# A change to a kernel

A Trainium2 kernel in Tile. Each change is traced through the code before it is run; then its result is given, and at the end why.

## The inputs

From the reference program:

~~~python
D_MODEL = 1024
BATCH = 1
SEQ = 512
DEPTH = 2
HEAD_DIM = 64
D_FF = 2816
ROPE_THETA = 10000.0
NORM_EPS = 1e-6
NEG_INF = -1e30
A_HEADS = 4
A_VDIM = 2 * HEAD_DIM
A_OUT = A_HEADS * A_VDIM
A_QBLOCK = 128
A_SIZES = (2 * A_HEADS * HEAD_DIM, 2 * A_HEADS * HEAD_DIM, A_OUT)
A_COLS = sum(A_SIZES)
B_HEADS = 8
B_DIM = B_HEADS * HEAD_DIM
B_W_RANK = 64
B_A_RANK = 64
B_G_RANK = 128
B_GN_EPS = 64e-5
B_SIZES = (B_DIM, B_DIM, B_DIM, B_W_RANK, B_A_RANK, B_G_RANK)
B_COLS = sum(B_SIZES)
AB_COLS = A_COLS + B_COLS
C_HEADS = 8
C_KV_GROUPS = 2
C_HPG = C_HEADS // C_KV_GROUPS
C_OUT = C_HEADS * HEAD_DIM
C_KVW = C_KV_GROUPS * HEAD_DIM
CMP_BLOCK = 32
CMP_STRIDE = 16
CMP_HIDDEN = 256
SLC_BLOCK = 64
N_SELECT = 16
WINDOW = 512
C_QBLOCK = 64
FORCE_BONUS = 1e4
C_SIZES = (C_OUT, C_KVW, C_KVW, C_KVW, C_KVW, C_KVW, C_KVW, 3 * C_HEADS)
C_COLS = sum(C_SIZES)
D_HEADS = 4
D_QK = 64
D_V = 128
D_OUT = D_HEADS * D_V
D_CHUNK = 64
D_CONV = 4
D_COLS = sum(D_SIZES)
~~~

The reference program's inputs, by name, type and shape:

~~~text
x: float32 [1, 512, 1024]
ffa_norm: float32 [2, 1024]
ffa_gate: float32 [2, 1024, 2816]
ffa_up: float32 [2, 1024, 2816]
ffa_down: float32 [2, 2816, 1024]
mix_norm: float32 [2, 1024]
ffb_norm: float32 [2, 1024]
ffb_gate: float32 [2, 1024, 2816]
ffb_up: float32 [2, 1024, 2816]
ffb_down: float32 [2, 2816, 1024]
ab_w_in: float32 [1, 1024, 3328]
ab_w_out: float32 [1, 1024, 1024]
diff_lam: float32 [1, 4, 64]
diff_subln: float32 [1, 128]
rwkv_mu: float32 [1, 1792]
rwkv_w0: float32 [1, 512]
rwkv_w2: float32 [1, 64, 512]
rwkv_a0: float32 [1, 512]
rwkv_a2: float32 [1, 64, 512]
rwkv_g2: float32 [1, 128, 512]
rwkv_kk: float32 [1, 512]
rwkv_ka: float32 [1, 512]
rwkv_rk: float32 [1, 8, 64]
rwkv_lnw: float32 [1, 512]
rwkv_lnb: float32 [1, 512]
cd_w_in: float32 [1, 1024, 2848]
cd_w_out: float32 [1, 1024, 1024]
nsa_pe_k: float32 [1, 32, 64]
nsa_w1_k: float32 [1, 2048, 256]
nsa_w2_k: float32 [1, 256, 64]
nsa_pe_v: float32 [1, 32, 64]
nsa_w1_v: float32 [1, 2048, 256]
nsa_w2_v: float32 [1, 256, 64]
mlstm_conv_w: float32 [1, 4, 512]
mlstm_conv_b: float32 [1, 512]
mlstm_ig_b: float32 [1, 4]
mlstm_fg_b: float32 [1, 4]
mlstm_norm: float32 [1, 512]
final_norm: float32 [1024]
~~~

## The kernel

This version passes the check below. Parts that the changes do not touch are left out, as marked.

~~~python
import math
from contextlib import ExitStack, contextmanager
import numpy as np
import concourse.bass as bass
import concourse.tile as tile
from concourse import mybir
F32 = mybir.dt.float32
FR = mybir.dt.float32r
BF = mybir.dt.bfloat16
AF = mybir.ActivationFunctionType
ALU = mybir.AluOpType
AX = mybir.AxisListType
P = 128
T = 512
NT = T // P
D = 1024
KD = D // P
DFF = 2816
NF = DFF // P
HF = NF // 2
EPS = 1e-6
NEG = -1e30
LC = 64
NCH = T // LC
EH = math.exp(-0.5)
N_CMP = 31
LEVELS = (2, 4, 8, 16)
def _rope(pos):
    inv = (10000.0 ** (-np.arange(0, 64, 2, dtype=np.float32) / 64)).astype(np.float32)
    ang = np.asarray(pos, np.float32)[:, None] * inv[None, :]
    ang = np.concatenate([ang, ang], axis=-1).astype(np.float32)
    sgn = np.concatenate([-np.ones(32, np.float32), np.ones(32, np.float32)])
    cos, sin = np.cos(ang).T, np.sin(ang).T
    return np.tile(cos, (2, 1)), np.tile(sin, (2, 1)), np.tile(sin * sgn[:, None], (2, 1))
def _pack(parts):
    cols, at = [], {}
    n = 0
    for name, a in parts:
        a = np.asarray(a, np.float32).reshape(P, -1)
        at[name] = (n, a.shape[1])
        n += a.shape[1]
        cols.append(a)
    return np.ascontiguousarray(np.concatenate(cols, axis=1)), at
def _constants():
    p = np.arange(P)
    c128 = np.arange(P)
    s, t = (p % LC)[:, None], np.arange(LC)[None, :]
    main = [
        ("ident", np.eye(P)),
        ("ones", np.ones((P, P))),
        ("causal", np.where(c128[None, :] <= p[:, None], 0.0, NEG)),
        ("causal_t", np.where(p[:, None] <= c128[None, :], 0.0, NEG)),
    ]
    cos, sin, sins = _rope(np.arange(T))
    rope = [("cos", cos), ("sin", sins)]
    rwkv = [
# ... lines 57 to 61 left out
        ("reset", np.tile((np.arange(T) % LC != 0), (P, 1))),
# ... lines 63 to 73 left out
    ]
    return {"main": _pack(main), "rope": _pack(rope), "rwkv": _pack(rwkv), "nsa": _pack(nsa)}
CONST = _constants()
HALF = (slice(0, 64), slice(64, 128))
LAM0 = 0.8 - 0.6 * math.exp(-0.3 * 0)
H64 = lambda ap: ap.rearrange("p (c t) -> p c t", t=LC)
BUFS = {
# ... lines 81 to 88 left out
AHEAD = {"inv": 500, "chain": 1000}
# ... lines 90 to 97 left out
class Trunk:
    def __init__(self, ctx, tc, a):
        self.tc, self.nc, self.a = tc, tc.nc, a
        nc = self.nc
        pool = lambda name, bufs, **kw: ctx.enter_context(tc.tile_pool(name=name, bufs=bufs, **kw))
        self.cp = pool("cp", 1)
        self.xp = pool("xp", KD)
        self.xwp = pool("xwp", KD)
        self.raw = pool("raw", BUFS["raw"])
        self.wsp = pool("wsp", BUFS["wsp"])
        self.tmp = pool("tmp", BUFS["tmp"])
        self.ps = None
        self.x, self.vecs = [None] * KD, {}
        self.xw = [None] * KD
        self.rstd = None
        self.table, self.looked_up = None, []
        arr, at = CONST["main"]
        main = self.cp.tile([P, arr.shape[1]], F32, name="c_main")
        self.main = lambda name: main[:, at[name][0]:at[name][0] + P]
        self.ident, self.ones, self.causal_t = self.main("ident"), self.main("ones"), self.main("causal_t")
        self.load_main = lambda c0, c1: nc.sync.dma_start(main[:, c0:c1], a["c_main"][:, c0:c1])
        self.eps = self.cp.tile([P, 1], F32, name="eps")
        nc.vector.memset(self.eps, EPS)
        self.identb = self.cp.tile([P, P], BF, name="identb")
        self.causal = self.cp.tile([P, 2 * P], BF, name="causal")
    @contextmanager
    def phase(self, name, **banks):
        with self.tc.tile_pool(name=name, bufs=1, reuse_waits="tile") as pool, \
                self.tc.tile_pool(name=name + "_ps", bufs=1, space=bass.MemoryType.PSUM, reuse_waits="tile") as ps:
            self.pool, self.ps, self.banks = pool, ps, banks
            yield pool
    def psum(self, tag="mm"):
        return self.ps.tile([P, T], F32, name="ps", tag="ps_" + tag, bufs=self.banks[tag])
    def temp(self):
        return self.tmp.tile([P, T], F32, name="t", tag="t")
    def tile(self, name, shape=(P, T), dt=F32):
        return self.pool.tile(list(shape), dt, name=name, bufs=BUFS.get(name, 1))
    def behind(self, ins, before):
        for b in before:
            self.tc.add_manual_dep(ins.ins, b.ins.name, mybir.DependencyInfo(
                mybir.DependencyClass.NoSync, mybir.DependencyReason.DATA), reason="table")
        return ins
    def act(self, *args, **kw):
        ins = self.nc.scalar.activation(*args, **kw)
        if self.table is not None:
            self.behind(ins, [self.table])
        self.looked_up.append(ins)
    def use_table(self, name):
        load = self.nc.scalar.preload_act_table_set(name)
        self.table = self.behind(load, self.looked_up)
        self.looked_up = []
    def log_exp_table(self):
        self.use_table("natural_log_exp_and_others")
    def load_const(self, pool, name):
        arr, at = CONST[name]
        t = pool.tile([P, arr.shape[1]], F32, name=f"c_{name}")
        self.nc.sync.dma_start(t, self.a[f"c_{name}"])
        return {k: t[:, o:o + n] for k, (o, n) in at.items()}, at
    def load_vectors(self, rows, dma):
        nc = self.nc
        total = sum(n for _, _, n in rows)
        vr = self.temp()[:, :P]
        n0 = 0
        for name, src, n in rows:
            dma(vr[n0:n0 + n, :], src)
            n0 += n
        p = self.psum()
        nc.tensor.transpose(p[:, :total], vr[:total, :], self.ident[:total, :total])
        vecs = self.cp.tile([P, total], F32, name="vecs_" + rows[0][0])
        nc.vector.tensor_copy(vecs, p[:, :total])
        n0 = 0
        for name, _, n in rows:
            self.vecs[name] = vecs[:, n0:n0 + n]
            n0 += n
    def late_vectors(self):
        a = self.a
        self.load_vectors([
            ("mix", a["mix_norm"].rearrange("l (r p) -> (l r) p", p=P), 16),
            ("ffb", a["ffb_norm"].rearrange("l (r p) -> (l r) p", p=P), 16),
            ("subln", a["diff_subln"], 1),
            ("mu", a["rwkv_mu"][0].rearrange("(r p) -> r p", p=P), 14),
            ("w0", a["rwkv_w0"][0].rearrange("(r p) -> r p", p=P), 4),
            ("a0", a["rwkv_a0"][0].rearrange("(r p) -> r p", p=P), 4),
            ("kk", a["rwkv_kk"][0].rearrange("(r p) -> r p", p=P), 4),
            ("ka", a["rwkv_ka"][0].rearrange("(r p) -> r p", p=P), 4),
            ("rk", a["rwkv_rk"][0].rearrange("(r h) p -> r (h p)", h=2), 4),
            ("lnw", a["rwkv_lnw"][0].rearrange("(r p) -> r p", p=P), 4),
            ("lnb", a["rwkv_lnb"][0].rearrange("(r p) -> r p", p=P), 4),
            ("cw", a["mlstm_conv_w"][0].rearrange("j (r p) -> (j r) p", p=P), 16),
            ("cb", a["mlstm_conv_b"][0].rearrange("(r p) -> r p", p=P), 4),
            ("mn", a["mlstm_norm"][0].rearrange("(r p) -> r p", p=P), 4),
        ], self.nc.gpsimd.dma_start)
    def vec(self, name, i):
        return self.vecs[name][:, i:i + 1]
    def mm3(self, out, w, x, start, stop):
        mm = self.nc.tensor.matmul
        mm(out, w[0], x[0], start=start, stop=False)
        mm(out, w[0], x[1], start=False, stop=False)
        mm(out, w[1], x[0], start=False, stop=stop)
    def weights(self, srcs, shape):
        nc = self.nc
        n = shape[0] * shape[1]
        view = lambda t: t[:, :n].rearrange("p (k c) -> p k c", k=shape[0])
        raw = self.raw.tile([P, D], F32, name="wraw")
        if sum(src.shape[-1] for _, src in srcs) < shape[1]:
            nc.gpsimd.memset(raw, 0.0)
        for c, src in srcs:
            nc.sync.dma_start(view(raw)[:, :, c:c + src.shape[-1]], src)
        hi = self.wsp.tile([P, D], FR, name="whi")
        lo = self.wsp.tile([P, D], FR, name="wlo")
        nc.scalar.activation(hi[:, :n], raw[:, :n], AF.Copy)
        nc.vector.tensor_sub(lo[:, :n], raw[:, :n], hi[:, :n].bitcast(F32))
        return view(hi), view(lo)
    def column_weights(self, w, *cols):
        if len(cols) == 1 and isinstance(cols[0], int):
            cols = ((0, cols[0], P),)
        return self.weights([(o, w[:, c:c + n].rearrange("(k p) c -> p k c", p=P)) for o, c, n in cols], (KD, P))
    def split_x(self, src, k, scale=None):
        nc = self.nc
        hi = self.xwp.tile([P, T], FR, name="xhi", tag="xhi")
        lo = self.xwp.tile([P, T], FR, name="xlo", tag="xlo")
        if scale is None:
            nc.scalar.activation(hi, src, AF.Copy)
            nc.vector.tensor_sub(lo, src, hi.bitcast(F32))
        else:
            nc.scalar.activation(hi, src, AF.Copy, scale=scale)
            nc.vector.scalar_tensor_tensor(lo, src, scale, hi.bitcast(F32), op0=ALU.mult, op1=ALU.subtract)
        return hi, lo
    def set_x(self, k, xt, norm=None):
        nc = self.nc
        self.x[k] = xt
        if norm is not None:
            self.xw[k] = self.split_x(xt, k, norm(k))
        sq = self.temp()
        nc.scalar.activation(sq, xt, AF.Square)
        if k == 0:
            self.acc = sq
        else:
            nc.vector.tensor_add(self.acc, self.acc, sq)
        if k == KD - 1 and norm is not None:
            p = self.psum()
            nc.tensor.matmul(p, self.ones, self.acc, start=True, stop=True)
            self.set_rstd(p)
    def set_rstd(self, p):
        nc = self.nc
        s = self.temp()
        self.act(s, p, AF.Sqrt, bias=self.eps, scale=1.0 / D)
        self.rstd = self.cp.tile([P, T], F32, name="rstd")
        nc.vector.reciprocal(self.rstd, s)
    def load_x(self, norm):
        nc, a = self.nc, self.a
        with self.phase("start", mm=8):
            self.load_main(0, P)
            xs = [self.tile("xi", (P, D)) for t in range(NT)]
            nc.sync.dma_start(xs[0], a["x"][0, :P, :])
            self.load_vectors([("ffa", a["ffa_norm"].rearrange("l (r p) -> (l r) p", p=P), 16)], nc.sync.dma_start)
            for t in range(1, NT):
                nc.sync.dma_start(xs[t], a["x"][0, t * P:(t + 1) * P, :])
            for k in range(KD):
                p = self.psum()
                for t in range(NT):
                    nc.tensor.transpose(p[:, t * P:(t + 1) * P], xs[t][:, k * P:(k + 1) * P], self.ident)
                self.x[k] = self.xp.tile([P, T], F32, name="x")
                nc.vector.tensor_copy(self.x[k], p)
                self.xw[k] = self.split_x(self.x[k], k, norm(k))
            self.load_main(P, 4 * P)
            nc.vector.tensor_copy(self.identb, self.ident)
            nc.vector.memset(self.causal[:, :P], 0.0)
            nc.vector.tensor_copy(self.causal[:, P:], self.main("causal"))
            p = self.psum()
            for k in range(KD):
                sq = self.temp()
                nc.scalar.activation(sq, self.x[k], AF.Square)
                nc.tensor.matmul(p, self.ones, sq, start=k == 0, stop=k == KD - 1)
            self.set_rstd(p)
    def ffn(self, wg, wu, wd, norm):
        nc = self.nc
        with self.phase("ffn", mm=8):
            if "mix" not in self.vecs:
                self.late_vectors()
            for half in range(2):
                hs = []
                for i in range(HF):
                    ft = half * HF + i
                    ws = [self.column_weights(w, ft * P) for w in (wg, wu)]
                    pg, pu = self.psum(), self.psum()
                    cut = KD - 1 if ft == 0 else KD
                    for k0, k1 in ((0, cut), (cut, KD)):
                        for p, w in zip((pg, pu), ws):
                            for k in range(k0, k1):
                                self.mm3(p, (w[0][:, k], w[1][:, k]), self.xw[k], k == 0, k == KD - 1)
                    g = self.tile("g")
                    nc.vector.tensor_mul(g, pg, self.rstd)
                    self.act(g, g, AF.Silu)
                    u = self.tile("u")
                    nc.vector.tensor_mul(u, pu, self.rstd)
                    nc.vector.tensor_mul(u, u, g)
                    hi, lo = self.tile("hhi", dt=FR), self.tile("hlo", dt=FR)
                    nc.scalar.activation(hi, u, AF.Copy)
                    nc.vector.tensor_sub(lo, u, hi.bitcast(F32))
                    hs.append((hi, lo))
                for dp in range(0, KD, 2):
                    pd = [self.psum(), self.psum()]
                    for i0 in range(0, HF, 4):
                        n = min(4, HF - i0)
                        r0 = (half * HF + i0) * P
                        w = self.weights([(0, wd[r0:r0 + n * P, dp * P:dp * P + 256].rearrange(
                            "(k p) c -> p k c", p=P))], (n, 256))
                        for j, p in enumerate(pd):
                            for i in range(n):
                                self.mm3(p, (w[0][:, i, j * P:j * P + P], w[1][:, i, j * P:j * P + P]), hs[i0 + i],
                                         i0 + i == 0, i0 + i == HF - 1)
                    for j, p in enumerate(pd):
                        x = self.x[dp + j]
                        nc.vector.scalar_tensor_tensor(x, p, 0.5, x, op0=ALU.mult, op1=ALU.add)
                        if half:
                            self.set_x(dp + j, x, norm)
    def project(self, *cols):
        w = self.column_weights(self.w_in, *cols)
        p = self.psum("mm")
        for k in range(KD):
            self.mm3(p, (w[0][:, k], w[1][:, k]), self.xw[k], k == 0, k == KD - 1)
        return p
    def scaled(self, name, *cols, scale=None):
        p = self.project(*cols)
        t = self.tile(name) if name else self.temp()
        if scale is None:
            self.nc.vector.tensor_mul(t, p, self.rstd)
        else:
            self.nc.vector.scalar_tensor_tensor(t, p, scale, self.rstd, op0=ALU.mult, op1=ALU.mult)
        return t
    def out_project(self, w, rows, outs, last, norm):
        nc = self.nc
        os_, ws = [], []
        ohi = self.wsp.tile([P, D], FR, name="whi")
        olo = self.wsp.tile([P, D], FR, name="wlo")
        for i, (r, o) in enumerate(zip(rows, outs)):
            hi, lo = ohi[:, i * T:(i + 1) * T], olo[:, i * T:(i + 1) * T]
            nc.scalar.activation(hi, o, AF.Copy)
            nc.vector.tensor_sub(lo, o, hi.bitcast(F32))
            os_.append((hi, lo))
            ws.append(self.weights([(0, w[r * P:(r + 1) * P, :].rearrange("p (k c) -> p k c", k=KD))], (KD, P)))
        for d in range(KD):
            p = self.psum("mm")
            for i, (ow, w_) in enumerate(zip(os_, ws)):
                self.mm3(p, (w_[0][:, d], w_[1][:, d]), ow, i == 0, i == len(rows) - 1)
            x = self.x[d]
            nc.vector.tensor_add(x, x, p)
            if last:
                self.set_x(d, x, norm)
    def rope(self, t, out_name, temp):
        nc = self.nc
        sw = self.tile(temp) if temp else self.temp()
        for b in range(4):
            nc.sync.dma_start(sw[b * 32:b * 32 + 32, :], t[(b ^ 1) * 32:(b ^ 1) * 32 + 32, :])
        out = self.tile(out_name)
        nc.vector.tensor_mul(sw, sw, self.trig["sin"])
        nc.vector.tensor_mul(out, t, self.trig["cos"])
        nc.vector.tensor_add(out, out, sw)
        return out
    def to_tokens(self, t, out, stream, rows=P):
        nc = self.nc
        p = self.psum(stream)
        for i in range(NT):
            nc.tensor.transpose(p[:, i * rows:(i + 1) * rows], t[:rows, i * P:(i + 1) * P], self.ident[:rows, :rows])
        nc.scalar.activation(out, p[:, :NT * rows].rearrange("p (a b) -> p a b", b=rows), AF.Copy)
        return out
    def to_columns(self, toks, stream):
        p = self.psum(stream)
        for i, t in enumerate(toks):
            self.nc.tensor.transpose(p[:, i * P:(i + 1) * P], t, self.ident)
        return p
    def softmax_rows(self, qs, k, i, z):
        nc = self.nc
        n, G = (i + 1) * P, len(qs)
        s = self.psum("s")
        if i < 2:
            nc.tensor.matmul(s[:, :G * n], self.identb, self.causal[:, None, 2 * P - n:].to_broadcast([P, G, n]),
                             start=True, stop=False)
            for j, q in enumerate(qs):
                nc.tensor.matmul(s[:, j * n:(j + 1) * n], q[:, i * P:n], k[:, :n], start=False, stop=j == G - 1)
        else:
            nc.tensor.matmul(s[:, :n], qs[0][:, i * P:n], k[:, :n], start=True, stop=False)
            nc.tensor.matmul(s[:, i * P:n], self.identb, self.causal[:, P:], start=False, stop=True)
        m = self.tile("sm_m", (P, 4))
        nc.vector.tensor_reduce(m[:, :G], s[:, :G * n].rearrange("p (h t) -> p h t", t=n), AX.X, ALU.max, negate=True)
        e = self.tile("sm_e")
        for j in range(G):
            self.act(e[:, j * n:(j + 1) * n], s[:, j * n:(j + 1) * n], AF.Exp, bias=m[:, j:j + 1], accum_out=z[:, j:j + 1])
        return e
    def transpose_rows(self, e, n, stream):
        nc = self.nc
        p = self.psum(stream)
        for j in range(n):
            nc.tensor.transpose(p[:, j * P:(j + 1) * P], e[:, j * P:(j + 1) * P], self.ident)
        t = self.tile("smT", (P, NT, P))
        nc.vector.tensor_copy(t[:, :n, :].rearrange("p a b -> p (a b)"), p[:, :n * P])
        return t
    def mix0(self, norm):
        a = self.a
        self.w_in, w_out = a["ab_w_in"][0], a["ab_w_out"][0]
        with self.phase("m0", **BANKS0):
            self.k0, _ = self.load_const(self.pool, "rwkv")
            self.trig, _ = self.load_const(self.pool, "rope")
            R, Dh, ob, oa = {}, {}, {}, {}
            self.diff_lambda()
            low = self.rwkv_low()
            for step, i in ORDER0:
                if step == "in":
                    R[i] = self.rwkv_in(i)
                elif step == "prep":
                    for _ in self.rwkv_prep(i, R[i], low):
                        pass
                elif step == "inv":
                    more = self.rwkv_prep(i + 1, R[i + 1], low) if i < 3 else iter(())
                    with self.tc.high_priority(AHEAD["inv"]):
                        for _ in self.rwkv_inverse(R[i]):
                            next(more, None)
                        for _ in more:
                            pass
                elif step == "chain":
                    with self.tc.high_priority(AHEAD["chain"]):
# ... lines 420 to 424 left out
                else:
                    self.out_project(w_out, (i, 4 + i), (oa[i], ob[i]), i == 3, norm)
    def shifted(self, c0, row, name):
        nc = self.nc
        p = self.project(c0)
        pr = self.tile("pr", (P, T + 1))
        nc.vector.memset(pr[:, 0:1], 0.0)
        nc.vector.tensor_mul(pr[:, 1:], p, self.rstd)
        t = self.temp()
        nc.scalar.activation(t, pr[:, :T], AF.Copy, scale=self.vec("mu", row))
        out = self.tile(name)
        nc.vector.scalar_tensor_tensor(out, pr[:, 1:], self.mu1[:, row:row + 1], t, op0=ALU.mult, op1=ALU.add)
        return out
    def rwkv_low(self):
        nc = self.nc
        self.mu1 = self.tile("mu1", (P, 14))
        nc.vector.tensor_scalar(self.mu1, self.vecs["mu"], -1.0, 1.0, op0=ALU.mult, op1=ALU.add)
        self.gneps = self.tile("gneps", (P, 2))
        nc.vector.memset(self.gneps[:, 0:1], 64e-5)
        nc.vector.memset(self.gneps[:, 1:2], 1e-12)
        wa = self.shifted(6 * T, 12, "wa")
        gl = self.shifted(6 * T + P, 13, "gl")
        self.act(wa[:64, :], wa[:64, :], AF.Tanh)
        self.act(gl, gl, AF.Sigmoid)
        return wa, gl
    def rwkv_in(self, hp):
        return {"in": [self.shifted((3 + i) * T + hp * P, 4 * i + hp, "rkv") for i in range(3)]}
    def rwkv_prep(self, hp, R, low):
        nc = self.nc
        mm = nc.tensor.matmul
        K0 = self.k0
        wa, gl = low
        cs = slice(hp * P, (hp + 1) * P)
        r, k, v = R["in"]
        wag = R["wag"] = self.tile("wag", (P, 2, P))
# ... lines 460 to 462 left out
        p = self.psum("pi")
        mm(p, wag[:64, 0, :], wa[:64, :], start=True, stop=True)
        sig = self.tile("tr")
        self.act(sig, p, AF.Sigmoid, bias=self.vec("w0", hp))
        p = self.psum("pi")
        mm(p, wag[64:, 0, :], wa[64:, :], start=True, stop=True)
        av = self.tile("tr")
        self.act(av, p, AF.Sigmoid, bias=self.vec("a0", hp))
        yield
        self.log_exp_table()
        s = self.tile("tr")
        nc.vector.tensor_tensor_scan(s, K0["reset"], sig, 0.0, ALU.mult, ALU.add)
        end = H64(s)[:, :, LC - 1:LC]
        pc = R["pc"] = self.tile("pc", (P, NCH))
        self.act(pc, end.rearrange("p c o -> p (c o)"), AF.Exp, scale=-EH)
        d = self.tile("tr")
        nc.vector.tensor_sub(H64(d), H64(s), end.to_broadcast([P, NCH, LC]))
        AR = R["AR"] = self.tile("AR", (P, NCH, P))
        BK = R["BK"] = self.tile("BK", (P, NCH, P))
        e = self.tile("tr")
# ... lines 483 to 487 left out
        sq = self.tile("tr")
        nc.scalar.activation(sq, k, AF.Square, scale=self.vec("kk", hp))
        p = self.psum("pi")
        mm(p, K0["blk"], sq, start=True, stop=True)
        yield
        self.act(sq, p, AF.Ln, bias=self.gneps[:, 1:2])
        self.act(sq, sq, AF.Exp, scale=-0.5)
        nc.vector.scalar_tensor_tensor(sq, k, self.vec("kk", hp), sq, op0=ALU.mult, op1=ALU.mult)
        nc.vector.scalar_tensor_tensor(AR[:, :, :LC], H64(sq), -1.0, H64(sig), op0=ALU.mult, op1=ALU.mult)
        nc.vector.tensor_mul(sq, sq, av)
        for j, h in enumerate(HALF):
            nc.vector.tensor_mul(BK[h, :, 64 * j:64 * j + 64], H64(sq)[h], H64(d)[h])
        nc.vector.tensor_scalar(av, av, 1.0, self.vec("ka", hp), op0=ALU.subtract, op1=ALU.mult)
        nc.vector.scalar_tensor_tensor(k, av, 1.0, k, op0=ALU.add, op1=ALU.mult)
# ... lines 502 to 505 left out
        p = self.psum("pi")
        mm(p, K0["blk"], r, start=True, stop=True)
        bonus = R["bonus"] = self.tile("bonus")
        nc.vector.tensor_mul(bonus, p, v)
    def rwkv_inverse(self, R):
        nc = self.nc
        mm = nc.tensor.matmul
        K0 = self.k0
        AR, BK = R["AR"], R["BK"]
# ... lines 515 to 518 left out
        for j, h in enumerate(HALF):
            Sa.append(self.tile(f"Sa{j}", square))
            Sr.append(self.tile(f"Sr{j}", square))
            for q in range(2):
                p = self.psum("pi")
                for c in range(4):
                    mm(p[:, c * P:(c + 1) * P], BK[h, 4 * q + c, :], AR[h, 4 * q + c, :], start=True, stop=True)
                for i, t in enumerate((Sa[j], Sr[j])):
                    nc.vector.tensor_mul(t[:, 4 * q:4 * q + 4, :],
                                         p.rearrange("p (c x) -> p c x", x=P)[:, :, i * LC:(i + 1) * LC],
                                         K0["score"][:, i * LC:(i + 1) * LC][:, None, :].to_broadcast([P, 4, LC]))
        A, X, Y = [self.tile(n, square) for n in "AXY"]
# ... lines 531 to 535 left out
        def products(lhs, rhs):
            p = self.psum("pi")
            for c in range(NCH):
                for h in HALF:
                    mm(p[h, c * LC:(c + 1) * LC], lhs[h, c, :], rhs[h, c, :], start=True, stop=True)
            return H64(p)
        for li in range(len(LEVELS)):
            yield
            p = products(A, X)
            W = self.tile("W", square)
            nc.vector.tensor_mul(W, p, bc(K0["lev"][:, li * LC:(li + 1) * LC]))
            p = products(Y, W)
            X2, Y2 = self.tile("X", square), self.tile("Y", square)
            nc.vector.tensor_add(X2, X, p)
            nc.vector.transpose(flat(Y2), flat(X2))
            X, Y = X2, Y2
# ... lines 552 to 554 left out
        Q = self.tile("Q", (P, NCH, 32))
        p = self.psum("pi")
        for c in range(NCH):
            for j in range(2):
                mm(p[hi[j], c * 32:(c + 1) * 32], Sa[j][lo[j], c, 32:], Y[lo[j], c, :32], start=True, stop=True)
        nc.vector.tensor_copy(Q[hi[0]], half(p, hi[0]))
        nc.scalar.activation(Q[hi[1]], half(p, hi[1]), AF.Copy)
        p = self.psum("pi")
        for c in range(NCH):
            for j in range(2):
                mm(p[lo[j], c * 32:(c + 1) * 32], Q[hi[j], c, :], X[hi[j], c, 32:], start=True, stop=True)
        nc.vector.tensor_copy(X[lo[0], :, 32:], half(p, lo[0]))
        nc.scalar.activation(X[lo[1], :, 32:], half(p, lo[1]), AF.Copy)
        R["X"] = X
    def rwkv_chain(self, hp, R, low):
        nc = self.nc
        mm = nc.tensor.matmul
        K0 = self.k0
        wa, gl = low
        AR, BK, Sa, Sr, X, pc = R["AR"], R["BK"], R["Sa"], R["Sr"], R["X"], R["pc"]
        v = R["in"][2]
        BT = self.tile("BT", (P, NCH, P))
        for q in range(2):
            p = self.psum("pc")
            for c in range(4):
                nc.tensor.transpose(p[:, c * P:(c + 1) * P], BK[:, 4 * q + c, :], self.ident)
            nc.scalar.activation(BT[:, 4 * q:4 * q + 4, :].rearrange("p c x -> p (c x)"), p, AF.Copy)
        UV = self.tile("UV", (P, NCH, P))
        vs = self.tile("tg").rearrange("p (m o t) -> p m o t", o=2, t=LC)
        v4 = v.rearrange("p (m o t) -> p m o t", o=2, t=LC)
        for o_ in range(2):
            nc.scalar.activation(vs[:, :, o_, :], v4[:, :, 1 - o_, :], AF.Copy)
        for w_, src in ((0, v), (1, vs.rearrange("p m o t -> p (m o t)"))):
            p = self.psum("pc")
            for m in range(4):
                nc.tensor.transpose(p[:, m * P:(m + 1) * P], src[:, m * P:(m + 1) * P], self.ident)
            p4 = p.rearrange("p (m x) -> p m x", x=P)
            UVm = UV.rearrange("p (m o) x -> p m o x", o=2)
            nc.vector.tensor_copy(UVm[64:, :, 1 - w_, :64], p4[64:, :, :64])
            nc.scalar.activation(UVm[:64, :, w_, 64:], p4[:64, :, 64:], AF.Copy)
        p = self.psum("pc")
        for c in range(NCH):
            for j, h in enumerate(HALF):
                kr = HALF[1 - j]
                mm(p[h, c * LC:(c + 1) * LC], Sa[j][kr, c, :], UV[kr, c, 64 * j:64 * j + 64], start=True, stop=True)
        BV = self.tile("BV")
        nc.scalar.activation(BV, p, AF.Copy)
        py = self.psum("py")
        S = S2 = None
        for c in range(NCH):
            w1 = BV[:, c * LC:(c + 1) * LC]
            if S is not None:
                pw = self.psum("pc")
                for j, h in enumerate(HALF):
                    mm(pw[h, :64], AR[h, c, :LC], S[h, :], start=True, stop=True)
                w2 = self.tile("w1", (P, LC))
                nc.vector.tensor_add(w2, pw[:, :64], w1)
                w1 = w2
            pu = self.psum("pc")
            for j, h in enumerate(HALF):
                mm(pu[h, :64], X[h, c, :], w1[h, :], start=True, stop=True)
            nc.vector.tensor_copy(UV[:64, c, :64], pu[:64, :64])
            nc.scalar.activation(UV[64:, c, 64:], pu[64:, :64], AF.Copy)
            if c < NCH - 1:
                ps = self.psum("pc")
                for j, h in enumerate(HALF):
                    mm(ps[h, :64], BT[:, c, 64 * j:64 * j + 64], UV[:, c, 64 * j:64 * j + 64], start=True, stop=True)
                S2 = self.tile("S", (P, LC))
                decay = pc[:, c + 1:c + 2]
                if S is None:
                    nc.vector.tensor_scalar(S2, ps[:, :64], decay, None, op0=ALU.mult)
                else:
                    sd = self.tile("Sq", (P, LC))
                    nc.scalar.activation(sd, S, AF.Copy, scale=decay)
                    nc.vector.scalar_tensor_tensor(S2, ps[:, :64], decay, sd, op0=ALU.mult, op1=ALU.add)
            for j, h in enumerate(HALF):
                mm(py[h, c * LC:(c + 1) * LC], UV[:, c, 64 * j:64 * j + 64], Sr[j][:, c, :], start=True, stop=S is None)
                if S is not None:
                    mm(py[h, c * LC:(c + 1) * LC], S[h, :], AR[h, c, LC:], start=False, stop=True)
            S = S2
        y, q = self.tile("tg"), self.tile("tg")
        nc.scalar.activation(y, py, AF.Copy)
        p = self.psum("pc")
        mm(p, K0["blk"], y, start=True, stop=True)
        nc.vector.scalar_tensor_tensor(y, p, -1.0 / 64, y, op0=ALU.mult, op1=ALU.add)
        nc.scalar.activation(q, y, AF.Square)
        p = self.psum("pc")
        mm(p, K0["blk"], q, start=True, stop=True)
        self.act(q, p, AF.Ln, bias=self.gneps[:, 0:1], scale=1.0 / 64)
        self.act(q, q, AF.Exp, scale=-0.5)
        nc.vector.scalar_tensor_tensor(y, y, self.vec("lnw", hp), q, op0=ALU.mult, op1=ALU.mult)
        nc.vector.scalar_tensor_tensor(y, y, self.vec("lnb", hp), R["bonus"], op0=ALU.add, op1=ALU.add)
        p = self.psum("pc")
        mm(p, R["wag"][:, 1, :], gl, start=True, stop=True)
        out = self.tile("ob")
        nc.vector.tensor_mul(out, p, y)
        return out
    def diff_lambda(self):
        nc, a = self.nc, self.a
        lm = self.temp()[:, :256].rearrange("p (j d) -> p j d", d=64)
        nc.sync.dma_start(lm, a["diff_lam"].rearrange("o j d -> o (j d)").to_broadcast([P, 256]).rearrange(
            "p (j d) -> p j d", d=64))
        ls = self.tile("ls", (P, 2))
# ... lines 658 to 660 left out
        self.nlam = self.tile("nlam", (P, 1))
        nc.vector.tensor_sub(self.nlam, ls[:, 1:2], ls[:, 0:1])
        nc.vector.tensor_scalar(self.nlam, self.nlam, -LAM0, None, op0=ALU.add)
        self.sub8 = self.tile("sub8", (P, 1))
        nc.vector.tensor_scalar(self.sub8, self.vec("subln", 0), 1.0 - LAM0, None, op0=ALU.mult)
    def diff_in(self, h):
        q = self.rope(self.scaled(None, h * P, scale=0.125), "qk", None)
        k = self.rope(self.scaled(None, T + h * P), "qk", None)
        v = self.to_tokens(self.scaled(None, 2 * T + h * P), self.tile("vtok", (P, NT, P)), "s")
        return q, k, v
    def diff_attend(self, q, k, v):
        nc = self.nc
        mm = nc.tensor.matmul
        on = self.tile("on", (P, NT, P))
        for i in range(NT):
            n = (i + 1) * P
            z = self.tile("z", (P, 2))
# ... lines 678 to 687 left out
            ss = self.tile("ss", (P, 1))
            junk = self.tile("junk", (P, P))
            nc.scalar.activation(junk, po[:, :P], AF.Square, accum_out=ss)
            self.act(ss, ss, AF.Ln, bias=self.eps, scale=1.0 / P)
            self.act(ss, ss, AF.Exp, scale=-0.5)
            nc.vector.tensor_scalar(on[:, i, :], po[:, :P], ss, None, op0=ALU.mult)
        p = self.to_columns([on[:, i, :] for i in range(NT)], "s")
        out = self.tile("oa")
        nc.vector.tensor_scalar(out, p, self.sub8, None, op0=ALU.mult)
        return out
    def mix1(self, norm):
        a = self.a
        self.w_in, w_out = a["cd_w_in"][0], a["cd_w_out"][0]
        with self.phase("m1", **BANKS1):
# ... lines 702 to 704 left out
            for step, i in ORDER1:
# ... lines 706 to 710 left out
                elif step == "v":
                    N["v", i] = self.to_tokens(self.scaled(None, (896, 1152)[i]), self.tile("nv", (P, NT, P)), "t")
# ... lines 713 to 738 left out
                elif step == "outm":
                    self.out_project(w_out, (4 + i, 5 + i), (om[i], om[i + 1]), False, norm)
                else:
                    self.out_project(w_out, (i, i + 1), (self.nsa_columns(N["on"], k) for k in (i, i + 1)), i == 2, norm)
    def mix1_gates(self):
        nc, a = self.nc, self.a
        g = self.scaled(None, (0, 1280, 24), (32, 2328, 4), (64, 2332, 4))
        bias = self.tile("gbias", (P, 1))
# ... lines 747 to 749 left out
        gt = self.to_tokens(g, self.tile("gt", (P, NT, 24)), "s", rows=24)
        li, lf = self.temp()[:4, :], self.temp()[:4, :]
        y, b = self.tile("pm")[:4, :], self.tile("dm")[:4, :]
        m = self.tile("fm", (4, T))
# ... lines 754 to 765 left out
        ccol = self.to_tokens(li, self.tile("ccol", (P, NT, 4)), "s", rows=4)
        mcol = self.to_tokens(b, self.tile("mcol", (P, NT, 4)), "s", rows=4)
        self.act(mcol, mcol, AF.Exp, scale=-1.0)
        return gt, m, ccol, mcol
    def mlstm_in(self, i):
        nc = self.nc
        p = self.project(1304 + i * P)
        pr = self.tile("cpr", (P, T + 3))
        nc.vector.memset(pr[:, :3], 0.0)
        nc.vector.tensor_mul(pr[:, 3:], p, self.rstd)
        t = self.tile("mqk")
        nc.scalar.activation(t, pr[:, :T], AF.Identity, scale=self.vec("cw", i), bias=self.vec("cb", i))
        for j in range(1, 4):
            nc.vector.scalar_tensor_tensor(t, pr[:, j:j + T], self.vec("cw", 4 * j + i), t, op0=ALU.mult, op1=ALU.add)
        return t
    def mlstm_values(self, h):
        v = self.scaled(None, 1816 + h * P)
        vt = self.tile("mvt", (P, NT, P + 1))
        self.nc.vector.memset(vt[:, :, P:], 1.0)
        self.to_tokens(v, vt[:, :, :P], "ms")
        return vt
    def mlstm_head(self, h, gates, qk, vt, og):
        nc = self.nc
        mm = nc.tensor.matmul
        _, m, ccol, mcol = gates
        rows = HALF[h % 2]
        q, k = qk[h // 2][rows], qk[2 + h // 2][rows]
        p = self.psum("ms")
        mm(p, self.ident[:4, h:h + 1].to_broadcast([4, P]), m, start=True, stop=True)
        pm = self.tile("pm")
        nc.scalar.activation(pm, p, AF.Copy)
        dm = self.tile("dm")
        nc.vector.tensor_sub(dm.rearrange("p (a b) -> p a b", b=P), pm.rearrange("p (a b) -> p a b", b=P),
                             self.causal_t[:, None, :].to_broadcast([P, NT, P]))
        ws = []
        for r in range(NT):
            s0 = r * P
            w = self.tile("mw")
# ... lines 804 to 807 left out
            p = self.psum("ms")
            mm(p[:, s0:], k[:, s0:s0 + P], q[:, s0:], start=True, stop=True)
            nc.vector.scalar_tensor_tensor(w[:, s0:], p[:, s0:], 0.125, w[:, s0:], op0=ALU.mult, op1=ALU.mult)
            ws.append(w)
        hn = self.tile("hn", (P, NT, P))
        z = self.tile("mz", (P, 2, NT))
        for s in range(NT):
# ... lines 815 to 822 left out
            junk = self.tile("junk", (P, P))
            nc.scalar.activation(junk, hn[:, s, :], AF.Square, accum_out=z[:, 1, s:s + 1])
        self.act(z[:, 1, :], z[:, 1, :], AF.Ln, bias=self.eps, scale=1.0 / P)
        self.act(z[:, 1, :], z[:, 1, :], AF.Exp, scale=-0.5)
        nc.vector.tensor_mul(hn, hn, z[:, 1, :][:, :, None].to_broadcast([P, NT, P]))
        p = self.to_columns([hn[:, s, :] for s in range(NT)], "ms")
        out = self.tile("om")
        nc.vector.scalar_tensor_tensor(out, p, self.vec("mn", h), og, op0=ALU.mult, op1=ALU.mult)
        return out
    def compress(self, zt, side):
        nc, a = self.nc, self.a
        z2 = self.tile("z2", (P, 2, T))
        nc.scalar.activation(z2[:64, 0, :], zt[:64, :], AF.Copy)
        nc.sync.dma_start(z2[64:, 0, :T - 1], zt[:64, 1:])
        nc.sync.dma_start(z2[:64, 1, :], zt[64:, :])
        nc.scalar.activation(z2[64:, 1, :T - 1], zt[64:, 1:], AF.Copy)
        pe = self.tile("pe", (P, 16))
        pr = self.tile("pe_raw", (16, P))
        nc.sync.dma_start(pr, a[f"nsa_pe_{side}"][0].rearrange("(m o) d -> m (o d)", o=2))
        p = self.psum("ms")
        nc.tensor.transpose(p[:, :16], pr, self.ident[:16, :16])
        nc.vector.tensor_copy(pe, p[:, :16])
        zs = self.tile("zs", (P, 16, 2, N_CMP))
# ... lines 846 to 849 left out
        for m0 in range(0, 16, 2):
            w = self.tile("cw1", (P, 2, 2 * P))
            nc.sync.dma_start(w, w1[:, m0:m0 + 2, :])
            for m in range(2):
                nc.tensor.matmul(ph[:2 * N_CMP, :2 * P], zs[:, m0 + m].rearrange("p g n -> p (g n)"), w[:, m, :],
                                 start=m0 + m == 0, stop=m0 + m == 15)
        hx, hr = [self.tile(n, (2 * N_CMP, 2 * P)) for n in ("hx", "hr")]
        nc.scalar.activation(hx, ph[:2 * N_CMP, :2 * P], AF.Copy)
        nc.scalar.activation(hr, ph[:2 * N_CMP, :2 * P], AF.Square)
        nc.vector.tensor_scalar(hr, hr, 0.044715, 1.0, op0=ALU.mult, op1=ALU.add)
        nc.vector.tensor_mul(hr, hr, hx)
# ... lines 861 to 866 left out
        for i in range(2):
            nc.tensor.transpose(p[:, i * 64:i * 64 + 2 * N_CMP], hr[:, i * P:(i + 1) * P], self.ident[:2 * N_CMP, :2 * N_CMP])
        hid = self.tile("hid", (P, 2, 2 * N_CMP))
        nc.vector.tensor_copy(hid, p[:, :P].rearrange("p (i c) -> p i c", i=2)[:, :, :2 * N_CMP])
        return hid
    def nsa_compress(self, N):
        nc, a = self.nc, self.a
        mm = nc.tensor.matmul
        w2 = self.tile("w2", (P, 2, 3, 64))
        nc.sync.dma_start(w2[:, :, 0, :], a["nsa_w2_k"][0].rearrange("(i p) d -> p i d", p=P))
# ... lines 877 to 886 left out
        kcmp = self.tile("kcmp", (P, 2, N_CMP))
# ... lines 888 to 897 left out
        vcmp = self.tile("vcmp", (P, 2, 4, 64))
        nc.vector.memset(vcmp, 0.0)
        for h in range(4):
            r = slice(32 * h, 32 * h + N_CMP)
            nc.scalar.activation(vcmp[r, :, h, :], p[r, :P].rearrange("p (g e) -> p g e", g=2), AF.Copy)
        N["kcmp"], N["vcmp"] = kcmp, vcmp
    def nsa_selected(self, N, b, i):
        nc = self.nc
        mm = nc.tensor.matmul
        q, kk, vv = N["q"], N["k", b], N["v", b]
        gi = N["gates"][:, i, :].rearrange("p (h b) -> p h b", b=3)
        G = max(1, NT // (i + 1))
        z = self.tile("nz", (P, 8))
# ... lines 911 to 922 left out
        t = self.tile("no") if i in N["on"] else self.tile("non")
        nc.vector.tensor_mul(t.rearrange("p (h e) -> p h e", e=64), po.rearrange("p (h e) -> p h e", e=64),
                             z[:, :, None].to_broadcast([P, 8, 64]))
        on = N["on"].setdefault(i, t)
        if on is not t:
            nc.vector.tensor_add(on, on, t)
    def nsa_compressed(self, N, i):
        nc = self.nc
        mm = nc.tensor.matmul
        q, kcmp, vcmp, on = N["q"], N["kcmp"], N["vcmp"], N["on"][i]
        gi = N["gates"][:, i, :].rearrange("p (h b) -> p h b", b=3)
        cols = slice(i * P, (i + 1) * P)
        e = self.tile("ce", (P, 8, 32))
        ev = e[:, :, :N_CMP]
        bc = lambda t, n=8: t[:, i * 32:i * 32 + N_CMP][:, None, :].to_broadcast([P, n, N_CMP])
        for g in range(2):
            p = self.psum("s")
            p3 = p[:, :P].rearrange("p (h n) -> p h n", n=32)
            for h in range(4):
                mm(p3[:, h, :N_CMP], q[h][HALF[g], cols], kcmp[HALF[g], 0, :], start=True, stop=True)
            nc.vector.tensor_add(ev[:, 4 * g:4 * g + 4], p3[:, :, :N_CMP], bc(self.k1["cadd"], 4))
        st = self.tile("cst", (P, 2, 8))
# ... lines 945 to 954 left out
        for g in range(2):
            nc.tensor.transpose(p[:, g * P:(g + 1) * P], e[:, 4 * g:4 * g + 4, :].rearrange("p h n -> p (h n)"), self.ident)
        et = self.tile("cet", (P, 2, P))
        nc.scalar.activation(et.rearrange("p g q -> p (g q)"), p[:, :256], AF.Copy)
        po = self.psum("t")
        for g in range(2):
            mm(po[:, g * 256:(g + 1) * 256], et[:, g, :], vcmp[:, g].rearrange("p h e -> p (h e)"), start=True, stop=True)
        nc.vector.tensor_add(on, on, po)
    def nsa_columns(self, toks, k):
        p = self.to_columns([toks[i][:, k * P:(k + 1) * P] for i in range(NT)], "t")
        out = self.tile("oc")
        self.nc.scalar.activation(out, p, AF.Copy)
        return out
    def finish(self, out):
        nc, a = self.nc, self.a
        with self.phase("end", mm=8):
            w = self.tile("fw", (P, D))
            nc.sync.dma_start(w, a["final_norm"].rearrange("(o d) -> o d", o=1).to_broadcast([P, D]))
            xs = [self.tile("xi", (P, D)) for _ in range(NT)]
            for k in range(KD):
                p = self.psum()
                for t in range(NT):
                    nc.tensor.transpose(p[:, t * P:(t + 1) * P], self.x[k][:, t * P:(t + 1) * P], self.ident)
                for t in range(NT):
                    cols = slice(k * P, (k + 1) * P)
                    nc.vector.tensor_mul(xs[t][:, cols], p[:, t * P:(t + 1) * P], w[:, cols])
            p = self.psum()
            for t in range(NT):
                nc.tensor.matmul(p[:, t:t + 1], self.acc[:, t * P:(t + 1) * P], self.ones[:, :1], start=True, stop=True)
            r = self.tile("fr", (P, NT))
            self.act(r, p[:, :NT], AF.Sqrt, bias=self.eps, scale=1.0 / D)
            nc.vector.reciprocal(r, r)
            for t in range(NT):
                if t % 2:
                    nc.scalar.activation(xs[t], xs[t], AF.Copy, scale=r[:, t:t + 1])
                else:
                    nc.vector.tensor_scalar(xs[t], xs[t], r[:, t:t + 1], None, op0=ALU.mult)
                nc.sync.dma_start(out[0, t * P:(t + 1) * P, :], xs[t])
def tile_trunk(tc, a, out):
    with ExitStack() as ctx:
        tr = Trunk(ctx, tc, a)
        norm = lambda name, layer: (lambda k: tr.vec(name, KD * layer + k))
        tr.load_x(norm("ffa", 0))
        for layer in range(2):
            tr.ffn(a["ffa_gate"][layer], a["ffa_up"][layer], a["ffa_down"][layer], norm("mix", layer))
            (tr.mix0, tr.mix1)[layer](norm("ffb", layer))
            tr.ffn(a["ffb_gate"][layer], a["ffb_up"][layer], a["ffb_down"][layer], norm("ffa", 1) if layer == 0 else None)
        tr.finish(out)
_INS = ['x', 'ffa_norm', 'ffa_gate', 'ffa_up', 'ffa_down', 'mix_norm', 'ffb_norm', 'ffb_gate', 'ffb_up', 'ffb_down',
# ... lines 1004 to 1007 left out
_OUTS = [((1, 512, 1024), 'float32')]
def kernel(**inputs):
# ... lines 1010 to 1017 left out
    for name, a in given.items():
        arrays[f"in_{name}_dram"] = a
        aps[name] = nc.dram_tensor(f"in_{name}_dram", a.shape, _mybir.dt.from_np(a.dtype), kind="ExternalInput").ap()
    (shape, dtype), = _OUTS
    out = nc.dram_tensor("out_0_dram", shape, _mybir.dt.from_np(np.dtype(dtype)), kind="ExternalOutput").ap()
# ... lines 1023 to 1027 left out
~~~

## The check

Each version is built for the chip and then run in the instruction-level simulator with its race detector on. The run must end, and the outputs must be finite and agree with the reference within bounds. A version can fail by a data race, a semaphore race, a deadlock, NaN or inf, wrong values, a read of memory that it has not written, or a refusal by the build. The simulator fills memory that was never written with NaN and refuses most reads of bytes that still belong to an earlier tile. Tile gives a tile its slot at its first write; tiles of one tag take their slots in the order in which the code first writes them, while other ready work may be reordered; a deadlock over slots is found when the kernel is built.

## Change 1, to the kernel above

~~~diff
--- before.py
+++ after.py
@@ -228,18 +228,21 @@
         self.x[k] = xt
         if norm is not None:
             self.xw[k] = self.split_x(xt, k, norm(k))
+        self.add_square(k)
+        if k == KD - 1 and norm is not None:
+            self.set_rstd()
+    def add_square(self, k):
+        nc = self.nc
         sq = self.temp()
-        nc.scalar.activation(sq, xt, AF.Square)
+        nc.scalar.activation(sq, self.x[k], AF.Square)
         if k == 0:
             self.acc = sq
         else:
             nc.vector.tensor_add(self.acc, self.acc, sq)
-        if k == KD - 1 and norm is not None:
-            p = self.psum()
-            nc.tensor.matmul(p, self.ones, self.acc, start=True, stop=True)
-            self.set_rstd(p)
-    def set_rstd(self, p):
-        nc = self.nc
+    def set_rstd(self):
+        nc = self.nc
+        p = self.psum()
+        nc.tensor.matmul(p, self.ones, self.acc, start=True, stop=True)
         s = self.temp()
         self.act(s, p, AF.Sqrt, bias=self.eps, scale=1.0 / D)
         self.rstd = self.cp.tile([P, T], F32, name="rstd")
@@ -257,24 +260,22 @@
                 p = self.psum()
                 for t in range(NT):
                     nc.tensor.transpose(p[:, t * P:(t + 1) * P], xs[t][:, k * P:(k + 1) * P], self.ident)
+                self.xw[k] = self.split_x(p, k, norm(k))
                 self.x[k] = self.xp.tile([P, T], F32, name="x")
-                nc.vector.tensor_copy(self.x[k], p)
-                self.xw[k] = self.split_x(self.x[k], k, norm(k))
-            self.load_main(P, 4 * P)
-            nc.vector.tensor_copy(self.identb, self.ident)
-            nc.vector.memset(self.causal[:, :P], 0.0)
-            nc.vector.tensor_copy(self.causal[:, P:], self.main("causal"))
-            p = self.psum()
-            for k in range(KD):
-                sq = self.temp()
-                nc.scalar.activation(sq, self.x[k], AF.Square)
-                nc.tensor.matmul(p, self.ones, sq, start=k == 0, stop=k == KD - 1)
-            self.set_rstd(p)
+                nc.scalar.activation(self.x[k], p, AF.Copy)
+    def after_load(self):
+        nc = self.nc
+        self.load_main(P, 4 * P)
+        for k in range(KD):
+            self.add_square(k)
+        self.set_rstd()
+        nc.vector.tensor_copy(self.identb, self.ident)
+        nc.vector.memset(self.causal[:, :P], 0.0)
+        nc.vector.tensor_copy(self.causal[:, P:], self.main("causal"))
+        self.late_vectors()
     def ffn(self, wg, wu, wd, norm):
         nc = self.nc
         with self.phase("ffn", mm=8):
-            if "mix" not in self.vecs:
-                self.late_vectors()
             for half in range(2):
                 hs = []
                 for i in range(HF):
@@ -286,6 +287,8 @@
                         for p, w in zip((pg, pu), ws):
                             for k in range(k0, k1):
                                 self.mm3(p, (w[0][:, k], w[1][:, k]), self.xw[k], k == 0, k == KD - 1)
+                    if self.rstd is None:
+                        self.after_load()
                     g = self.tile("g")
                     nc.vector.tensor_mul(g, pg, self.rstd)
                     self.act(g, g, AF.Silu)
~~~

### Trace

1. Hunks in order.
 - `set_x`: the square and accumulate move into `add_square(k)`, which reads `self.x[k]` and uses tag `t`. The ones-matmul moves into `set_rstd()`, which takes its own bank.
 - `load_x`: `split_x` now reads PSUM `p` directly, and `self.x[k]` is written by ScalarE rather than VectorE. The tail is removed: constants, squares, rstd.
 - `after_load` is new: the `c_main` DMA of columns 128 to 512, eight `add_square` calls, `set_rstd`, `identb`, `causal`, `late_vectors`.
 - `ffn`: the early `late_vectors` call is removed, and `after_load` runs after the first matmul group when `self.rstd is None`.

2. Operands of the new `split_x(p, k, norm(k))`. `scale` is not None, so the calls are `activation(hi, src, AF.Copy, scale=scale)` and `scalar_tensor_tensor(lo, src, scale, hi.bitcast(F32), ...)`. Is a PSUM source legal in both? ScalarE may read PSUM. The VectorE form has `p` from PSUM and `hi` from SBUF as tensors, with a [128,1] SBUF scalar. The Trainium skill's PSUM page allows at most one PSUM tensor input for VectorE and does not count pointer scalars, so one tensor input is within the rule. All of them start at partition 0, so no quadrants differ. Outputs are SBUF `xhi` and `xlo`, still float32r.

3. Values of the split. `hi` is rounded `p*scale`, and `lo` is `p*scale - hi`. `p` holds four complete fp32 transposes, at columns 0, 128, 256 and 384, that together fill 512. The old `x[k]` was a copy of the same words. `self.x[k]` now comes from a `Copy` with no scale, so the residual stream keeps its values.

4. Do ScalarE and VectorE meet in one bank? For each k, three readers touch `p`: ACT for `hi`, DVE for `lo`, ACT for `x[k]`. `lo` needs `hi`, which orders the first pair. `x[k]` on ACT against `lo` on DVE has no data edge, and on the chip two engines reading one bank and quadrant collide. Both access one PSUM tile, and Tile orders any same-bank pair from two engines within a tensor, so the `lo` read precedes the second ACT read. The bank question is answered by that ordering and not by the in-order queues.

5. Bank reuse in "start" with `mm=8`: load_vectors takes one bank, then k=0..6 take the other seven and k=7 needs the first again. That bank's reader is the `vecs` copy, which waits on no later tile. Leaving the phase, the last readers are those of step 4, and the ffn PSUM pool waits for them under Tile's releases. The xs slots are read only by transposes.

6. Who writes `ffa` before `norm(k)`? `load_vectors([("ffa", ...)])` still runs in `load_x` before the k loop and writes 16 columns. `norm(0)` through `norm(7)` read columns 0 to 7. Its transpose uses `ident`, loaded by `load_main(0, P)`. Both remain.

7. First trip of ffn, layer 0, half 0, i=0. `pg, pu` take two banks and ft=0 gives `cut` = 7: k=0..6 for both banks, then k=7 for both, with `start` only at k=0 and `stop` only at k=7. These matmuls read `xw` and the weights, neither of which needs `rstd`. Then `self.rstd is None` holds from `__init__`, since `load_x` no longer sets it. `after_load` runs before `tensor_mul(g, pg, self.rstd)`, so that line gets a tile and not None. At i=1 and in every later ffn `rstd` is set, so `after_load` runs once.

8. Does the ones-matmul read unwritten SBUF? `self.ones` is columns 128 to 256 of `main`. `self.load_main(P, 4 * P)` is the first call in `after_load`, and Tile puts a wait on that DMA before the matmul. `causal` (columns 256 to 384) is read later by the `tensor_copy`, and `causal_t` only in mix1. The DMA destination does not overlap `ident`, which the transposes read. Any wait Tile adds there only points backwards.

9. Tag `t` in `after_load`. `sq0` becomes `self.acc` and stays live through k=1..7. `sq1` to `sq7` are each read once by `tensor_add(self.acc, self.acc, sq)`. Could a held `acc` starve the tag? `BUFS["tmp"]` is left out, but the demand can be counted: `acc` plus one square is two slots. Each `sq` frees after its add, which depends only on `acc` and that `sq`. The set_x sequence in later ffns has the same live set of `acc` plus squares. Next `s` is first written after the matmul that reads `acc`, again at most two live. Then `vr` comes from the gpsimd DMAs and can wait for `s`, whose reciprocal waits on nothing later. No cycle closes over these slots.

10. Banks in `after_load`: `pg`, `pu` are held, `set_rstd` takes a third and `late_vectors` a fourth, out of eight. `pg` and `pu` are released by the multiplications with `rstd`. `rstd` needs the third bank, the squares of `x`, `ones` and `eps`, none of which needs `pg`, `pu` or a later weight tile. Trip i=1 takes banks five and six, i=2 seven and eight, and i=3 reuses banks that earlier tiles have released. There is no slot loop here either.

11. Could weights lock against `after_load`? Both whi/wlo pairs of i=0 are consumed by the matmuls already written before `after_load`. Nothing inside it allocates from `raw` or `wsp`. The constant DMA sits on the sync queue after the i=0 weight loads. Those wait at most for raw slots freed by ACT and DVE, work which has no dependence on `main` columns 128 and up.

12. `set_rstd()` itself. `matmul(p, self.ones, self.acc, start=True, stop=True)` sums over partitions, giving in every row the sum of x squared over 1024 features, because `acc` added all eight k elementwise. Before, PSUM accumulated eight matmuls; only the rounding order changes. `scale=1.0 / D` and `eps` are the same. `p` is [128,512] fp32, exactly one bank. In `set_x` the order at k=7 is still square, add, matmul, with the same guard `norm is not None`. The last ffn with `norm=None` leaves `acc` for `finish`, as its lines read it.

13. `add_square` uses `self.x[k]`; in `set_x` that was assigned `xt` on the first line. In `after_load` all eight entries are written by the ACT copies. The first in-place update of `x` is in the down projection of half 0, after the squares in code. The WAR edge makes that update wait for the Square of the old value.

14. Late vectors: the row counts are 16+16+1+14, seven fours (28), 16, and 4+4, in total 99, under 128. `norm("mix", 0)` is a lambda evaluated in `set_x` at half 1, after `after_load` in half 0, so `vecs["mix"]` exists. mix0 reads `mu` and `w0` later still. `identb` and `causal` are written before mix0 reads them. Their source columns come from both `load_main` calls.

15. Names and table handling: `set_rstd(p)` has no remaining caller with an argument among the printed lines. The Sqrt goes through `self.act` while `self.table` is None, so it gets no manual edge and joins `looked_up`. Later table loads are placed behind it in code order, which is forward. Sqrt before Silu at i=0 keeps the old program order as well.

16. Weighing. No step left a fault open. The riskiest new access is the pair of readers from two engines on one PSUM bank in `load_x`, which Tile's ordering within a tensor closes. Next is the deferred `rstd`, closed by `if self.rstd is None: self.after_load()` ahead of its first use. The hidden `BUFS` values remain a small uncertainty, though two temp slots suffice. The forecast is a pass.

Verdict before the run: it passes the check (chance of passing: 93 in 100).

### Result

The version passed the check.

## Why change 1 passed

A near version read memory that it had not written, or went out of bounds:

~~~text
RuntimeError: Attempt to read data for sbuf tensor c_main_73 (id: 6) accessed memory that's uninitialized
~~~

From that version to this one:

~~~diff
--- before.py
+++ after.py
@@ -266,8 +266,8 @@
     def after_load(self):
         nc = self.nc
+        self.load_main(P, 4 * P)
         for k in range(KD):
             self.add_square(k)
         self.set_rstd()
-        self.load_main(P, 4 * P)
         nc.vector.tensor_copy(self.identb, self.ident)
         nc.vector.memset(self.causal[:, :P], 0.0)
~~~

The easiest place to break was the ones-matmul. `set_rstd()` now issues `nc.tensor.matmul(p, self.ones, self.acc, start=True, stop=True)`, and `self.ones` is columns 128 to 255 of `main`. `load_x` fills only columns 0 to 127 with `self.load_main(0, P)`. The rest comes from `self.load_main(P, 4 * P)`, which in this version is the first call of `after_load`. The DMA is therefore traced before the read, and Tile turns that write-then-read into a wait.

The near version has the same calls with the load after `self.set_rstd()`. The matmul is then traced with no earlier writer of those columns. A later DMA can only be ordered behind that read, so the bytes are still unwritten. Its message names `c_main_73` as uninitialized SBUF. It gives no instruction or columns, so the reader is likely this matmul: of the calls moved across, only `set_rstd` reads late columns of `main`.

The rule is that Tile derives waits from code order and does not pull a later write ahead of an earlier read. It follows from Tile's tracking of accesses and is supported by the message. The other new risk, ScalarE and VectorE reading one PSUM bank in `split_x(p, ...)`, is ordered by Tile's same-bank tracking. The chip itself was not run.

The trace in hindsight. The forecast was right. Step 8 decided it: it places `load_main(P, 4 * P)` first in `after_load` and closes the read of `self.ones`, the fault of the near version. Step 16 ranks the PSUM reader pair as the riskiest access and does not mention `ones`, though the near run shows the load order was the live risk. Recounted: 99 vector rows, eight banks with released ones reused at i=3, two `t` slots enough for `after_load`. Step 8's "`causal_t` only in mix1" rests partly on left-out lines such as those of `diff_attend`. The pass settles the doubt about the hidden `BUFS` values as far as the build and simulator go. It does not settle the bank question on the chip.

To carry over. When a change splits or moves a constant load together with its users, list the columns that each moved read takes and confirm that the DMA filling them stands earlier in code order, because Tile only orders a read behind writes traced before it.
